# A change to a kernel

A Trainium2 kernel in Tile for eight cores. Each change is traced through the code before it is run; then its result is given, and at the end why.

## The inputs

From the reference program:

~~~python
D_MODEL = 1024
BATCH = 1
SEQ = 1024
DEPTH = 2
HEAD_DIM = 64
N_RWKV_HEADS = 8
D_RWKV = N_RWKV_HEADS * HEAD_DIM
N_DIFF_HEADS = 4
D_DIFF = N_DIFF_HEADS * 2 * HEAD_DIM
DECAY_LORA = 64
AAA_LORA = 64
GATE_LORA = 128
RWKV_COLS = 3 * D_RWKV + DECAY_LORA + AAA_LORA + GATE_LORA
AB_COLS = RWKV_COLS + 3 * D_DIFF
RWKV_GN_EPS = 64e-5
ROPE_THETA = 500000.0
ROPE_DIM = HEAD_DIM // 4
Q_BLOCK = 128
CHUNK = 128
GMLP_GROUPS = 8
D_GMLP = D_MODEL
D_FF = 2816
CONV_W = 3
N_AB = (DEPTH + 1) // 2
N_C = DEPTH // 2
DEEPNORM_ALPHA = (2 * DEPTH) ** 0.25
DEEPNORM_BETA = (8 * DEPTH) ** -0.25
kernel_name = 'hybrid_rwkv7_diffattn_gmlp_convffn'
~~~

The reference program's inputs, by name, type and shape, before any split over the cores:

~~~text
x: bfloat16 [1, 1024, 1024]
ab_w_in: bfloat16 [1, 1024, 3328]
ab_shift_mu: bfloat16 [1, 1792]
ab_w0: bfloat16 [1, 512]
ab_w2: bfloat16 [1, 64, 512]
ab_a0: bfloat16 [1, 512]
ab_a2: bfloat16 [1, 64, 512]
ab_g2: bfloat16 [1, 128, 512]
ab_k_k: bfloat16 [1, 512]
ab_k_a: bfloat16 [1, 512]
ab_r_k: bfloat16 [1, 8, 64]
ab_lnx_g: bfloat16 [1, 512]
ab_lnx_b: bfloat16 [1, 512]
ab_lam_q1: bfloat16 [1, 64]
ab_lam_k1: bfloat16 [1, 64]
ab_lam_q2: bfloat16 [1, 64]
ab_lam_k2: bfloat16 [1, 64]
ab_subln_g: bfloat16 [1, 128]
ab_w_out: bfloat16 [1, 1024, 1024]
c_w_in: bfloat16 [1, 1024, 2048]
c_b_in: bfloat16 [1, 2048]
c_ln_g: bfloat16 [1, 1024]
c_ln_b: bfloat16 [1, 1024]
c_w_s: bfloat16 [1, 8, 128, 128]
c_b_s: bfloat16 [1, 8, 128]
c_w_out: bfloat16 [1, 1024, 1024]
ln1_g: bfloat16 [2, 1024]
ln1_b: bfloat16 [2, 1024]
ffn_w_up: bfloat16 [2, 1024, 5632]
ffn_conv_w: bfloat16 [2, 3, 2816]
ffn_conv_b: bfloat16 [2, 2816]
ffn_w_down: bfloat16 [2, 2816, 1024]
ln2_g: bfloat16 [2, 1024]
ln2_b: bfloat16 [2, 1024]
~~~

## The kernel

This version passes the check below. Parts that the changes do not touch are left out, as marked.

~~~python
import contextlib
import math
import ml_dtypes
import numpy as np
import concourse.bass as bass
from concourse import mybir
from concourse.replica_groups import get_cc_xor_peer_info
BF = mybir.dt.bfloat16
F32 = mybir.dt.float32
AF = mybir.ActivationFunctionType
ALU = mybir.AluOpType
AX = mybir.AxisListType
GROUPS = [list(range(8))]
ALPHA = 4.0 ** 0.25
DECAY_C = math.exp(-0.5)
NCT = 22
# ... lines 17 to 21 left out
def _tables():
    i = np.arange(128)
    j = np.arange(64)
    eye = np.eye(128)
# ... lines 26 to 31 left out
    t["eye"] = eye
# ... lines 33 to 35 left out
    hi = np.float64(np.float32(ALPHA).astype(ml_dtypes.bfloat16))
    t["ahi"] = hi * eye
    t["alo"] = (ALPHA - hi) * eye
# ... lines 39 to 49 left out
    t["eye2"] = two(np.eye(64))
# ... lines 51 to 56 left out
def _rope():
# ... lines 58 to 60 left out
    C = np.ones((128, 1024), np.float32)
    S = np.zeros((128, 1024), np.float32)
# ... lines 63 to 68 left out
def kernel(tc, ins, outs):
# ... lines 70 to 72 left out
    V, S, G, T = nc.vector, nc.scalar, nc.gpsimd, nc.tensor
# ... lines 74 to 80 left out
    es = contextlib.ExitStack()
    with es:
        cp = es.enter_context(tc.sbuf_pool(name="const", bufs=1))
        wp = es.enter_context(tc.sbuf_pool(name="W", bufs=NSLOT))
        kp = es.enter_context(tc.sbuf_pool(name="keep", bufs=1))
# ... lines 86 to 88 left out
        order = [0]
        def slot(name):
            i = order[0] % (NSLOT + 4) - NSLOT
            order[0] += 1
# ... lines 93 to 105 left out
        def load_cols(name, src):
            n = src.shape[1]
            t = slot(name).rearrange("p (k n) -> p k n", n=512)
            v = src.rearrange("(k p) n -> p k n", p=128)
# ... lines 110 to 112 left out
        def load_rows(name, src):
            n = src.shape[0] // 128
            t = slot(name).rearrange("p (k n) -> p k n", n=1024)
            v = src.rearrange("(k p) n -> p k n", p=128)
# ... lines 117 to 120 left out
        def plan(name, fn, src):
            todo.append((name, fn, src))
        def plan_ffn(l):
            for half in range(2):
                for g in range(6):
                    c0 = half * 2816 + g * 512
                    plan(f"up{l}_{half * 6 + g}", load_cols, ins["ffn_w_up"][l][:, c0 : c0 + (512 if g < 5 else 256)])
            for g in range(6):
                plan(f"dn{l}_{g}", load_rows, ins["ffn_w_down"][l][g * 512 : min(2816, g * 512 + 512), :])
        for b in range(2):
            plan(f"wout{b}", load_cols, ins["ab_w_out"][0][:, b * 512 : (b + 1) * 512])
# ... lines 132 to 134 left out
        for b in range(2):
            plan(f"cout{b}", load_cols, ins["c_w_out"][0][:, b * 512 : (b + 1) * 512])
        plan_ffn(1)
        wt = {}
        def more(n=1):
            for _ in range(n):
                if todo:
                    name, fn, src = todo.pop(0)
                    wt[name] = fn(name, src)
        ntab = tab.shape[1]
        tabs = cp.tile([128, ntab], BF, name="tabs_sb")
        eye = cp.tile([128, 128], BF, name="eye")
        S.dma_start(out=eye[:], in_=tab_d[:, 0:128])
        tb = {n: tabs[:, o : o + w] for n, (o, w) in offs.items()}
        ones = cp.tile([128, 128], BF, name="ones")
        V.memset(ones[:], 1.0)
        ohs = cp.tile([128, 8], F32, name="ohs")
        epsc = cp.tile([128, 2], F32, name="epsc")
        V.memset(epsc[:, 0:1], 1e-5)
        V.memset(epsc[:, 1:2], 64e-5)
        recvA = kp.tile([128, 8, 128], BF, name="recvA")
        recvR = kp.tile([128, 8, 64], BF, name="recvR")
        xoT = kp.tile([128, 8, 128], BF, name="xoT")
        gate = kp.tile([128, 512], BF, name="gate")
        par = kp.tile([128, 18], F32, name="par")
        lamc = kp.tile([128, 1], F32, name="lamc")
        lncol = kp.tile([128, 64], F32, name="lncol")
        ccol = [kp.tile([128, 88], F32, name=f"ccol{l}") for l in range(2)]
        sub = kp.tile([128, 128], BF, name="sub")
        with contextlib.ExitStack() as fs:
            fp = fs.enter_context(tc.sbuf_pool(name="front", bufs=1))
            pp = fs.enter_context(tc.psum_pool(name="fps", bufs=2))
            def ps(tag, dt=F32, shape=None):
                return pp.tile(shape or [128, 512], dt, name="ps" + tag, tag=tag)
# ... lines 169 to 209 left out
            HS = (slice(0, 64), slice(64, 128))
# ... lines 211 to 226 left out
            p0 = fs.enter_context(contextlib.ExitStack())
# ... lines 228 to 233 left out
            ET = mybir.EngineType
            es_man = fs.enter_context(contextlib.ExitStack())
            es_man.enter_context(tc.manual_schedule(engines={ET.SP}))
# ... lines 237 to 239 left out
            for i, src in enumerate(
# ... lines 241 to 250 left out
            ):
                (G if i in (0, 6, 7) else nc.sync).dma_start(out=pr64[i : i + 1, :], in_=src)
# ... lines 253 to 258 left out
            for h in range(2):
                pt = ps("ab"[h], BF, [128, 4, 128])
                for k in range(4):
                    kk = h * 4 + k
                    T.transpose(pt[:, k, :], xow[:, kk * 128 : (kk + 1) * 128], eye)
                if h == 0:
                    V.tensor_copy(xoT[:, 0:4, :], pt[:])
                else:
                    S.activation(xoT[:, 4:8, :], pt[:], AF.Copy)
            pq = ps("p", BF, [128, 64])
            T.transpose(pq[:, 8:10], prX[:, :], eye[0:2, 0:2])
            V.tensor_copy(par[:, 8:10], pq[:, 8:10])
            V.tensor_scalar(dv[:, 8:10], par[:, 8:10], -1.0, 1.0, ALU.mult, ALU.add)
            xsend = xoT[:].rearrange("p k t -> p (k t)")
            xdst = [arX[:, h * 4096 : (h + 1) * 4096].rearrange("p (r f) -> p r f", r=8) for h in range(2)]
            with tc.collective(replica_groups=GROUPS, shared_outs=[xdst[0], xdst[1], rcx[:]], sems=3) as cc:
# ... lines 275 to 277 left out
                for k in range(8):
                    T.matmul(px[:, 0:128], lhsT=wx[:, k, :], rhs=xoT[:, k, :], start=(k == 0), stop=(k == 7))
                t1x = gt[:, 0, :]
                S.activation(t1x, px[:, 0:128], AF.Identity, scale=dv[:, 8:9])
                V.scalar_tensor_tensor(snd[:, 1:128], px[:, 0:127], par[:, 8:9], t1x[:, 1:128], ALU.mult, ALU.add)
# ... lines 283 to 289 left out
                pw = ps("y")
                for k in range(6):
                    T.matmul(pw[:], lhsT=wx[:, k % 8, :], rhs=xsend[:, 0:512], start=True, stop=True)
                T.transpose(pq[0:64, 0:8], pr64[:, :], eye[0:8, 0:8])
                T.transpose(pq[64:128, 0:8], pr64[:, :], eye[0:8, 0:8])
# ... lines 295 to 297 left out
                V.tensor_scalar(dv[:, 0:7], par[:, 0:7], -1.0, 1.0, ALU.mult, ALU.add)
# ... lines 299 to 303 left out
                V.tensor_scalar(dv[64:128, 12:13], par[64:128, 4:5], -0.5, 1.0, ALU.mult, ALU.add)
                G.tensor_copy(wk[:, :, 64:128], wk[:, :, 0:64])
                G.tensor_copy(wa[:, 64:128], wa[:, 0:64])
# ... lines 307 to 309 left out
            V.tensor_tensor(rcx[:, 1:8, 0], rcx[:, 1:8, 128], rcx[:, 0:7, 129], ALU.add)
# ... lines 311 to 324 left out
            for i, n in enumerate(["q1", "k1", "q2", "k2"]):
                gsm(out=lam4[:, i, :], in_=ins["ab_lam_" + n][0:1, :].partition_broadcast(128))
            gsm(out=sub[:], in_=ins["ab_subln_g"][0:1, :].partition_broadcast(128))
# ... lines 328 to 330 left out
            for i, n in enumerate(["ln1_g", "ln1_b", "ln2_g", "ln2_b"]):
# ... lines 332 to 334 left out
            p3 = p0.enter_context(tc.sbuf_pool(name="p3", bufs=1))
            SL = [slice(b * 512, (b + 1) * 512) for b in range(2)]
            C8 = [slice(b * 8, b * 8 + 8) for b in range(2)]
            P4 = [slice(b * 4, b * 4 + 4) for b in range(2)]
            B2 = range(2)
            thw = [p3.tile([128, 512], F32, name=f"thw{b}", tag="t1", bufs=3) for b in B2]
            tha = [Xf[:, SL[b]] for b in B2]
            pz = [ps("p") for b in B2]
            pa = [ps("y") for b in B2]
            for b in B2:
                T.matmul(pz[b][:], lhsT=wa[0:64, :], rhs=rcx[0:64, b * 4 : b * 4 + 4, 0:128], start=True, stop=True)
# ... lines 346 to 353 left out
            def e_w(b):
                S.activation(thw[b][:], pz[b][:], AF.Tanh, scale=0.5, bias=dv[:, 1:2])
            def e_scan(b):
                V.tensor_scalar(thw[b][:], thw[b][:], -0.5 * DECAY_C, -0.5 * DECAY_C, ALU.mult, ALU.add)
                V.tensor_tensor_scan(L[b], scm, thw[b][:], 0.0, ALU.mult, ALU.add)
            def e_a(b):
                S.activation(tha[b], pa[b][:], AF.Tanh, scale=0.5, bias=dv[:, 2:3])
            def e_f(b):
                V.tensor_scalar(f[:, SL[b]], tha[b], dv[:, 11:12], dv[:, 12:13], ALU.mult, ALU.add)
            Lv = [L[b].rearrange("p (c t) -> p c t", t=64) for b in B2]
            def e_i(b):
                S.activation(Ei[:, SL[b]], L[b], AF.Exp, scale=-1.0)
# ... lines 366 to 369 left out
            def mix_a(p, i, name, b):
                t1s[name, b] = p3.tile([128, 512], F32, name=f"t1{name}{b}", tag="t1", bufs=3)
                S.activation(t1s[name, b][:], p[b][:], AF.Identity, scale=dv[:, i : i + 1])
            def mix_b(p, muc, name, b, dst, lc):
# ... lines 374 to 378 left out
                else:
                    V.tensor_tensor(dst[:, c0 : c0 + 1], lastc[:, lc : lc + 1], t1[:, 0:1], ALU.add)
                V.scalar_tensor_tensor(dst[:, c0 + 1 : c0 + 512], p[b][:, 0:511], muc, t1[:, 1:512], ALU.mult, ALU.add)
            sq = {}
            pss = {}
            def square(b):
                sq[b] = (raw, Qt)[b][0:64].rearrange("p a b -> p (a b)")
                S.activation(sq[b], KB[0:64, SL[b]], AF.Square)
                pss[b] = ps("p")
                for c in range(4):
                    T.matmul(pss[b][:, c : c + 1], lhsT=sq[b][:, c * 128 : (c + 1) * 128], rhs=ones[0:64, 0:1], start=True, stop=True)
            def inv_norm(b):
                V.tensor_scalar(rr[:, P4[b]], pss[b][:, 0:4], 1e-24, None, ALU.max)
                V.reciprocal(rr[:, P4[b]], rr[:, P4[b]])
                G.tensor_tensor(mkN[:, P4[b], :], tb["off"][:, None, :].to_broadcast([128, 4, 64]), rr[:, P4[b], None].to_broadcast([128, 4, 64]), ALU.mult)
            def k_side(b):
# ... lines 395 to 397 left out
                G.tensor_copy(AD[64:128, SL[b]], AV[0:64, SL[b]])
                G.tensor_tensor(v3(BH[:, SL[b]]), v3(Bt[:, SL[b]]), Ec[:, C8[b], None].to_broadcast([128, 8, 64]), ALU.mult)
# ... lines 400 to 403 left out
            def r_side2(b):
                V.tensor_tensor(v3(RR[0:64, SL[b]]), v3(RV[0:64, SL[b]]), Ep[0:64, C8[b], 1:65], ALU.mult)
                G.tensor_copy(RR[64:128, SL[b]], RR[0:64, SL[b]])
# ... lines 407 to 409 left out
            def bonus(b):
                p = ps("p")
                for c in range(4):
                    T.matmul(p[:, c : c + 1], lhsT=k2c[b][:, c * 128 : (c + 1) * 128], rhs=ones[0:64, 0:1], start=True, stop=True)
                S.activation(bon[:, P4[b]], p[:, 0:4], AF.Copy)
            mp = fs.enter_context(tc.sbuf_pool(name="mid", bufs=1))
            def mtile(name, n=64):
                return mp.tile([128, 8, n], BF, name=name)
# ... lines 418 to 423 left out
            Sst = mp.tile([128, 9, 64], BF, name="Sst")
# ... lines 425 to 431 left out
            def qmm(g, p, *terms):
                for i in range(4):
                    for n, (l, r) in enumerate(terms):
                        for h in range(2):
                            T.matmul(p[HS[h], i, :], lhsT=l(h, g * 4 + i), rhs=r(h, g * 4 + i), start=(n == 0), stop=(n == len(terms) - 1))
            def cmm(g, lt, rt, lo):
                p = p4t(g)
                for c in range(8):
                    T.matmul(p[HS[c % 2], c // 2, :], lhsT=ch(lt, lo, g * 8 + c), rhs=ch(rt, lo, g * 8 + c), start=True, stop=True)
                return p
            q = lambda t, lo=0, n=64: (lambda h, pi: t[HS[h], pi, lo : lo + n])
            eyq = lambda h, pi: eye[HS[h], HS[h]]
            def evac(eng, dst, p):
                if eng == "S":
                    S.activation(dst, p, AF.Copy)
# ... lines 447 to 461 left out
            def s_first(g):
                pf[g] = cmm(g, AV, Bt, 0)
                S.activation(dg[:, GP[g], :], pf[g][:], AF.Copy)
            def s_d(g):
                for i in range(4):
                    c = g * 4 + i
                    V.scalar_tensor_tensor(D[:, c, :], pf[g][:, i, :], rr[:, c : c + 1], tb["blk"], ALU.mult, ALU.mult)
                G.tensor_tensor(N[:, GP[g], :], dg[:, GP[g], :], mkN[:, GP[g], :], ALU.mult)
            def s_dt(g):
                p = p4t(g)
                qmm(g, p, (q(D), eyq))
                S.activation(Dt[:, GP[g], :], p[:], AF.Copy)
            def s_aak(g):
                p = cmm(g, Bt, AD, 1)
                V.tensor_tensor(AakT[:, GP[g], :], p[:], bcm(tb["strict"]), ALU.mult)
            def s_tok(g, src, dst, eng):
                p = ps("ab"[g], BF, [128, 4, 128])
                for i in range(4):
                    c = g * 4 + i
                    T.transpose(p[:, i, :], src[:, c * 128 : (c + 1) * 128], eye)
                evac(eng, dst[:, GP[g], :], p[:])
                if dst is tkA:
                    G.tensor_tensor(X0[:, GP[g], 0:64], tkA[:, GP[g], 0:64], rrb(g, 64), ALU.mult)
# ... lines 485 to 488 left out
            def s_ar(g, lo, dst):
                p = cmm(g, Bt, RR, lo)
                S.activation(raw[:, GP[g], :], p[:], AF.Copy)
                G.tensor_tensor(dst[:, GP[g], :], raw[:, GP[g], :], bcm(tb["incl"]), ALU.mult)
            def s_dg(g):
                for h in range(2):
                    G.tensor_tensor(
                        dg[HS[h], GP[g], :],
                        tb["eye2"][HS[h], None, :].to_broadcast([64, 4, 64]),
# ... lines 498 to 502 left out
            def s_y0(g):
                py[g] = ps("y", F32, [128, 4, 64])
                for c in range(8):
                    h, i = c % 2, c // 2
                    pi, hs = g * 4 + i, HS[h]
                    T.matmul(py[g][hs, i, :], lhsT=ArbT[hs, pi, :], rhs=X[hs, pi, 64:128], start=(c < 2), stop=False)
                    T.matmul(py[g][hs, i, :], lhsT=ArkT[hs, pi, :], rhs=tkA[hs, pi, 64:128], start=False, stop=False)
            def s_m(g):
# ... lines 511 to 514 left out
                for i in range(4):
                    pi = g * 4 + i
                    T.matmul(p[hi_, i, :], lhsT=tkB[lo_, pi, 0:64], rhs=X[lo_, pi, 0:64], start=True, stop=False)
                    T.matmul(p[hi_, i, :], lhsT=eye[lo_, lo_], rhs=dg[lo_, pi, :], start=False, stop=True)
                S.activation(Me[hi_, GP[g], :], p[hi_], AF.Copy)
            def s_pe(g):
# ... lines 521 to 525 left out
                S.activation(Pe[hi_, GP[g], :], p[hi_], AF.Copy)
            def s_mm(g):
# ... lines 528 to 531 left out
                S.activation(MMt[lo_, GP[g], :], p[lo_], AF.Copy)
# ... lines 533 to 540 left out
            def s_qt(g):
                p = p4t(g)
                qmm(g, p, (q(X), q(ArbT)), (eyq, lambda h, pi: RR[HS[h], (2 * pi + h) * 64 : (2 * pi + h) * 64 + 64]))
                S.activation(Qt[:, GP[g], :], p[:], AF.Copy)
            st = mp.tile([128, 8, 6], F32, name="st")
            ag = mp.tile([128, 8, 2], F32, name="ag")
            rst = mp.tile([128, 8], F32, name="rst")
            bb, ynb = D, mkN
            def s_state(pi, eng):
# ... lines 550 to 554 left out
                if eng == "S":
                    T.matmul(p[lo_, :], lhsT=eye[lo_, lo_], rhs=PP[lo_, pi, :], start=True, stop=False)
                    T.matmul(p[lo_, :], lhsT=MMt[lo_, pi, :], rhs=Sst[lo_, pi, :], start=False, stop=True)
                    S.activation(Sst[lo_, pi + 1, :], p[lo_, :], AF.Copy)
                    return
                T.matmul(p[lo_, :], lhsT=MMt[lo_, pi, :], rhs=Sst[lo_, pi, :], start=True, stop=True)
                V.tensor_tensor(Sst[lo_, pi + 1, :], p[lo_, :], PP[lo_, pi, :], ALU.add)
            def s_odd(g):
# ... lines 563 to 568 left out
                V.tensor_tensor(Sst[hi_, g * 4 + i0 : g * 4 + 4, :], p[hi_, i0:4, :], Pe[hi_, g * 4 + i0 : g * 4 + 4, :], ALU.add)
# ... lines 570 to 575 left out
            def s_bb(g):
                G.tensor_tensor(bb[:, GP[g], :], tkA[:, GP[g], 64:128], bon[:, GP[g], None].to_broadcast([128, 4, 64]), ALU.mult)
                G.tensor_tensor(bb[:, GP[g], :], bb[:, GP[g], :], lnx[:, 1:2, :].to_broadcast([128, 4, 64]), ALU.add)
            def s_stats(g):
                for i in range(4):
                    V.bn_stats(st[:, g * 4 + i, :], py[g][:, i, :])
                for i in range(4):
                    V.bn_aggr(ag[:, g * 4 + i, :], st[:, g * 4 + i, :])
            def s_norm():
                S.activation(rst[:], ag[:, :, 1], AF.Sqrt, bias=epsc[:, 1:2])
                V.reciprocal(rst[:], rst[:])
                V.scalar_tensor_tensor(ag[:, :, 1], ag[:, :, 0], -1.0, rst[:], ALU.mult, ALU.mult)
                for i in range(4):
                    V.tensor_scalar(ynb[:, i, :], py[0][:, i, :], ag[:, i, 0:1], rst[:, i : i + 1], ALU.subtract, ALU.mult)
                    c = 4 + i
                    S.activation(ynb[:, c, :], py[1][:, i, :], AF.Identity, scale=rst[:, c : c + 1], bias=ag[:, c, 1:2])
                for g in range(2):
                    gp = GP[g]
                    V.tensor_tensor(ynb[:, gp, :], ynb[:, gp, :], lnx[:, 0:1, :].to_broadcast([128, 4, 64]), ALU.mult)
                    V.tensor_tensor(sendR[:, gp, :], ynb[:, gp, :], bb[:, gp, :], ALU.add)
            mx = mp.tile([128, 16], F32, name="mx")
            nm = mp.tile([128, 8], BF, name="nm")
            rc = mp.tile([128, 8], F32, name="rc")
# ... lines 599 to 614 left out
            def qk_proj(b):
                p = ps("y")
                for k in range(8):
                    T.matmul(p[:], lhsT=wqk[:, k, :], rhs=xcol(k, b * 4, b * 4 + 4), start=(k == 0), stop=(k == 7))
                    if k % 2:
                        yield
                S.activation(qk[:, SL[b]], p[:], AF.Copy)
                py_free[0] += 1
            def rope_half(b):
                pr = ps("p")
                T.matmul(pr[:], lhsT=tb["perm"], rhs=qk[:, SL[b]], start=True, stop=True)
                yield
                V.tensor_tensor(rs2[:, SL[b]], pr[:], rope[:, 1, SL[b]], ALU.mult)
                V.tensor_tensor(qk[:, SL[b]], qk[:, SL[b]], rope[:, 0, SL[b]], ALU.mult)
                yield
                V.tensor_tensor(Qr[0:64, SL[b]], qk[0:64, SL[b]], rs2[0:64, SL[b]], ALU.add)
                V.tensor_tensor(Kr[0:64, SL[b]], qk[64:128, SL[b]], rs2[64:128, SL[b]], ALU.add)
                yield
            def v_proj(b):
                p = ps("y", F32, [128, 4, 128])
                for t in range(4):
                    for k in range(8):
                        T.matmul(p[:, t, :], lhsT=xcol(k, b * 4 + t, b * 4 + t + 1).rearrange("p a t -> p (a t)"), rhs=wvd[:, k, :], start=(k == 0), stop=(k == 7))
                    yield
                S.activation(Va[:, b * 4 : b * 4 + 4, 0:128], p[:], AF.Copy)
                py_free[0] += 1
            def gate_a():
                pg = ps("p")
                for k in range(8):
                    T.matmul(pg[:, 0:128], lhsT=wg[:, k, :], rhs=xoT[:, k, :], start=(k == 0), stop=(k == 7))
                for k in range(8):
                    T.matmul(pg[:, 128:136], lhsT=wg[:, k, :], rhs=xg[k // 4][:, :, k % 4, 127], start=(k == 0), stop=(k == 7))
                more(4)
                yield
                S.activation(gt[:, 0, :], pg[:, 0:128], AF.Identity, scale=dv[:, 9:10])
                V.tensor_tensor(gl[:], pg[:, 128:136], ohs[:], ALU.mult)
# ... lines 651 to 656 stand in the diff
                    p = ps("p", BF, [128, 128])
                    T.transpose(p[:, 0:88], crow[l][:, :], eye[0:88, 0:88])
                    S.activation(ccol[l][:], p[:, 0:88], AF.Copy)
                p = ps("p", BF, [128, 64])
                T.transpose(p[:], lrow[:, :], eye[0:64, 0:64])
                S.activation(lncol[:], p[:], AF.Copy)
                p = ps("p", BF, [128, 64])
                T.transpose(p[:, 0:8], prU[:, :], eye[0:8, 0:8])
                V.tensor_copy(par[:, 10:18], p[:, 0:8])
                lp = gt[:].rearrange("p a (b c) -> p (a b) c", c=64)[:, 0:2, :]
                ls = dv[:, 14:16]
                V.tensor_tensor(lp, lam4[:, 0:4:2, :], lam4[:, 1:4:2, :], ALU.mult)
                V.reduce_sum(ls, lp, axis=AX.X)
                S.activation(ls, ls, AF.Exp)
                V.tensor_tensor(lamc[:], dv[:, 15:16], dv[:, 14:15], ALU.subtract)
                V.tensor_scalar(lamc[:], lamc[:], -0.2, None, ALU.add)
                S.activation(gt[:, 0, :], gt[:, 1, :], AF.Tanh, scale=0.5)
                V.tensor_scalar(gs[:], gt[:, 0, :], 0.5, 0.5, ALU.mult, ALU.add)
                yield
                pg2 = ps("p")
                T.matmul(pg2[:], lhsT=gs[:], rhs=g2[:], start=True, stop=True)
                yield
                S.activation(gate[:], pg2[:], AF.Copy)
            def pieces():
                yield from qk_proj(0)
                yield from both(qk_proj(1), rope_half(0))
                yield from rope_half(1)
                yield from maxes(0)
                yield from both(exps(0), v_proj(0))
                yield from both(maxes(1), v_proj(1))
                yield from gate_a()
                yield from exps(1)
                yield from gate_b()
            def maxes(hq):
                for i in range(hq * 4, hq * 4 + 4):
                    nk = (i + 1) * 128
                    for b in range(2):
                        lo, hi = b * 512, min(nk, b * 512 + 512)
                        if hi <= lo:
                            continue
                        p = ps("p")
                        last = hi == nk
                        T.matmul(p[:, 0 : hi - lo], lhsT=Qr[0:64, i * 128 : (i + 1) * 128], rhs=Kr[0:64, lo:hi], start=True, stop=not last)
                        if last:
                            T.matmul(p[:, hi - lo - 128 : hi - lo], lhsT=eye, rhs=tb["neg_qk"], start=False, stop=True)
                        yield
                        V.reduce_max(mx[:, i + 8 * b : i + 8 * b + 1], p[:, 0 : hi - lo], axis=AX.X)
# ... lines 704 to 708 left out
                for j in range(4):
                    T.matmul(p[64:65, j * 128 : (j + 1) * 128], lhsT=nm[:, i0 + j : i0 + j + 1], rhs=eye, start=True, stop=True)
                yield
                S.activation(Qr[64:65, i0 * 128 : i0 * 128 + 512], p[64:65, :], AF.Copy)
            def exps(hq):
                for j in range(4 * hq + 4):
# ... lines 715 to 719 left out
                    if diag:
                        T.matmul(p[:, 0:128], lhsT=eye, rhs=tb["neg_kq"], start=False, stop=True)
                    yield
                    o = base[j] * 128 + q0 - j * 128
                    S.activation(PTf[:, o : o + n], p[:, 0:n], AF.Exp, scale=0.125)
            def pvs():
                for i in range(8):
# ... lines 727 to 730 left out
                    V.reciprocal(rc[:, i : i + 1], p[:, 128:129])
                    S.activation(sendA[:, i, :], p[:, 0:128], AF.Copy, scale=rc[:, i : i + 1])
                with tc.collective(replica_groups=GROUPS, shared_outs=[recvA[:]], sems=1) as cc:
                    (rsem,) = cc.sems
                    inc = cc.remote_dma_broadcast_einops(recvA[:], sendA[:], remote_sem=rsem, rearrange="R p S f -> S p R f")
                    cc.wait_inc(rsem, inc, acquire=[recvA[:]])
            todo_p = [pieces(), pvs()]
            def fill(n=1, w=0):
                for _ in range(n):
# ... lines 740 to 824 left out
            fill(3)
            for g in R2: s_pe(g)
            for g in R2: s_mm(g)
            fill(3)
            for g in R2: s_pp(g)
            for g in R2: s_qt(g)
            while py_free[0] < 4:
                fill(1)
            for g in R2: s_y0(g)
            for pi in range(4):
                s_state(pi, "S")
                fill(2)
            s_odd(0)
            for pi in range(4, 7):
                s_state(pi, "V")
                fill(2)
            s_out(0)
            s_odd(1)
            fill(1)
            s_out(1)
            s_stats(0)
            s_stats(1)
            fill(100)
            fill(4, 1)
            s_norm()
            fill(100, 1)
            es_man.close()
            with tc.collective(replica_groups=GROUPS, shared_outs=[recvR[:]], sems=1) as cc:
                (rsem,) = cc.sems
                inc = cc.remote_dma_broadcast_einops(recvR[:], sendR[:], remote_sem=rsem, rearrange="R p S f -> S p R f")
                cc.wait_inc(rsem, inc, acquire=[recvR[:]])
        sp = es.enter_context(tc.sbuf_pool(name="tok", bufs=1, reuse_waits="tile"))
        pp = es.enter_context(tc.psum_pool(name="tps", bufs=8))
        def ps(dt=F32, shape=None):
            return pp.tile(shape or [128, 512], dt, name="pt", tag="pt")
        wsT = sp.tile([128, 8, 128], BF, name="wsT")
        rw = sp.tile([33, 8, 128], BF, name="rw")
        lb = sp.tile([33, 1024], BF, name="lb")
        wsr = sp.tile([128, 8, 128], BF, name="wsr")
        bv = sp.tile([1, 1024], BF, name="bv")
        lg = sp.tile([128, 1024], BF, name="lg")
        lnw = sp.tile([128, 2, 1024], BF, name="lnw")
        def late_loads(x):
            G.memset(rw[:], 0.0)
            G.memset(lb[:], 0.0)
            G.memset(lb[32:33, :], 1.0)
            def ld(**k):
                tc.add_manual_dep(
                    nc.sync.dma_start(**k).ins,
                    x.ins.name,
                    mybir.DependencyInfo(mybir.DependencyClass.Sync, mybir.DependencyReason.DATA),
                    reason="behind the exchange",
                )
            ld(out=lb[0:1, :], in_=ins["c_ln_b"][0:1, :])
            ld(out=rw[32:33, :, :], in_=ins["c_b_s"][0:1, :, :])
            ld(out=wsr[:], in_=ins["c_w_s"][0].rearrange("g t s -> t g s"))
            ld(out=bv[:], in_=ins["c_b_in"][0:1, 1024:2048])
            ld(out=lg[:], in_=ins["c_ln_g"][0:1, :].partition_broadcast(128))
            for j, n in enumerate("gb"):
                ld(out=lnw[:, j, :], in_=ins[f"ln2_{n}"][1:2, :].partition_broadcast(128))
        def late_constants():
            for h in range(2):
                p = ps(BF, [128, 4, 128])
                for k in range(4):
                    T.transpose(p[:, k, :], wsr[:, h * 4 + k, :], eye)
                V.tensor_tensor(wsT[:, h * 4 : h * 4 + 4, :], p[:], tb["incl_t"][:, None, :].to_broadcast([128, 4, 128]), ALU.mult)
            for h in range(2):
                p = ps(F32, [128, 4, 128])
# ... lines 893 to 992 stand in the diff
                a01 = mp.tile([128, NCT, 2], F32, name=f"a01{l}")
                cw = ccol[l]
                hs = mp.tile([128, 2 * NCT], BF, name=f"hs{l}")
                hsv = hs[:].rearrange("p (c t) -> p c t", t=2)
# ... lines 997 to 1005 stand in the diff
                    acc = mp.tile([128, 4, 128], F32, name=f"acc{l}_{g}", tag="acc", bufs=2)
                    for c in range(n):
                        ct = g * 4 + c
                        S.activation(acc[:, c, :], p[:, c, :], AF.Identity, scale=cw[:, 44 + ct : 45 + ct], bias=cw[:, 66 + ct : 67 + ct])
                        V.scalar_tensor_tensor(acc[:, c, 2:128], Gt[:, ct, 3:129], cw[:, 22 + ct : 23 + ct], acc[:, c, 2:128], ALU.mult, ALU.add)
                        V.scalar_tensor_tensor(cv[:, ct, 2:128], Gt[:, ct, 2:128], cw[:, ct : ct + 1], acc[:, c, 2:128], ALU.mult, ALU.add)
                    G.tensor_copy(a01[:, g * 4 : g * 4 + n, :], acc[:, 0:n, 0:2])
                hr = mp.tile([128, 8, 2 * NCT], BF, name=f"hr{l}")
                with tc.collective(replica_groups=GROUPS, shared_outs=[hr[:]], sems=1) as cc:
                    (rsem,) = cc.sems
                    inc = cc.remote_dma_broadcast_einops(hr[:], hs[:], remote_sem=rsem, repeat="R p f -> S p R f")
                    cc.wait_inc(rsem, inc, acquire=[hr[:]])
                hm = mp.tile([128, 8, 2 * NCT], F32, name=f"hm{l}", tag="hm")
                V.tensor_tensor(hm[:], hr[:], ohs[:, :, None].to_broadcast([128, 8, 2 * NCT]), ALU.mult)
                with nc.allow_low_precision(reason="one-hot select"):
                    V.reduce_sum(Gt[:, :, 0:2], hm[:].rearrange("p r (c t) -> p c t r", t=2), axis=AX.X)
                for j in range(2):
                    fx = mp.tile([128, NCT, 2], F32, name=f"fx{l}{j}", tag="fx")
                    V.tensor_tensor(fx[:], Gt[:, :, j : j + 2], cw[:, j * 22 : (j + 1) * 22, None].to_broadcast([128, NCT, 2]), ALU.mult)
                    V.tensor_tensor(a01[:] if j == 0 else cv[:, :, 0:2], a01[:], fx[:], ALU.add)
                for g in range(6):
                    n = 4 if g < 5 else 2
                    p = ps(F32, [128, 4, 128])
                    for c in range(n):
                        for k in range(8):
                            T.matmul(p[:, c, :], lhsT=wt[f"up{l}_{g + 6}"][:, k, c * 128 : (c + 1) * 128], rhs=xt[:, k, :], start=(k == 0), stop=(k == 7))
                    more()
                    gs_ = slice(g * 4, g * 4 + n)
                    S.activation(cv[:, gs_, :], cv[:, gs_, :], AF.Silu)
# ... lines 1035 to 1048 stand in the diff
                S.activation(v[:, b * 512 : (b + 1) * 512], p[:], AF.Gelu)
            u = mp.tile([128, 8, 128], BF, name="u")
            for h in range(2):
                p = ps(F32, [128, 4, 128])
                for c in range(4):
                    for k in range(8):
                        T.matmul(p[:, c, :], lhsT=wt[f"cin{h}"][:, k, c * 128 : (c + 1) * 128], rhs=x2[:, k, :], start=(k == 0), stop=(k == 7))
# ... lines 1056 to 1062 stand in the diff
            um = mp.tile([128, 8, 128], BF, name="um")
            for h in range(2):
                p = ps(F32, [128, 4, 128])
                for c in range(4):
                    g = h * 4 + c
# ... lines 1068 to 1084 stand in the diff
                    rank = arm.logical % 8
                    if rank:
                        to = get_cc_xor_peer_info(arm.logical, rank, node_id_4=arm.node_id_4)
                        for b in range(2):
                            cc.remote_dma(fin[b][:, rank, :], x4[b][:], remote_sem=cc.sems[b], pid=to.peer_pid, routing_id=to.peer_routing_id, dma_engine_mask=to.peer_dma_mask)
                    else:
                        n = 0
                        for r in range(1, 8):
                            far = get_cc_xor_peer_info(arm.logical ^ r, r, node_id_4=arm.node_id_4)
                            n += bin(far.peer_dma_mask).count("1")
                        cc.wait_entry_barrier(synchronizes=[f[:] for f in fin])
                        for b in range(2):
                            nc.sync.dma_start(out=ov[:, 0, cols[b]], in_=x4[b][:])
                        for b in range(2):
                            cc.wait_inc(cc.sems[b], n, acquire=[fin[b][:]])
                        for b in range(2):
                            nc.sync.dma_start(out=ov[:, 1:, cols[b]], in_=fin[b][:, 1:, :])
~~~

## The check

Each version is built for the chip and then run in the instruction-level simulator with its race detector on. The run must end, and the outputs must be finite and agree with the reference within bounds. A version can fail by a data race, a semaphore race, a deadlock, NaN or inf, wrong values, a read of memory that it has not written, or a refusal by the build. The simulator fills memory that was never written with NaN and refuses most reads of bytes that still belong to an earlier tile. Tile gives a tile its slot at its first write; tiles of one tag take their slots in the order in which the code first writes them, while other ready work may be reordered; a deadlock over slots is found when the kernel is built. The race detector takes semaphore waits and drains, with what follows from them, as order. Queue order serves between TensorE's matmuls and transposes, except in the row-tile case below; on another engine it does not order a compute instruction's write after an earlier compute instruction's read, whatever the distance. It also counts as data races, when nothing orders them, two engines on one PSUM bank and 32-partition quadrant, reads included; two matmuls from different row tiles of one tiling mode into one bank and quadrant; and two Pool instructions in which different Q7 cores both read or both write the same 16 partitions, the cores being counted from each operand's start partition. A wait on an engine's compute instruction covers its earlier compute instructions. Most reads of SBUF or PSUM bytes last written under another tensor's name are refused, padding included.

## Change 1, to the kernel above

~~~diff
--- before.py
+++ after.py
@@ -651,6 +651,7 @@
                 V.reduce_sum(dv[:, 10:11], gl[:], axis=AX.X)
                 V.scalar_tensor_tensor(gt[:, 1, 1:128], pg[:, 0:127], par[:, 9:10], gt[:, 0, 1:128], ALU.mult, ALU.add)
                 V.scalar_tensor_tensor(gt[:, 1, 0:1], dv[:, 10:11], par[:, 9:10], gt[:, 0, 0:1], ALU.mult, ALU.add)
+                G.tensor_scalar(xoT[:], xoT[:], ALPHA, None, ALU.mult)
                 yield
             def gate_b():
                 for l in range(2):
@@ -893,100 +894,103 @@
                 for k in range(4):
                     T.matmul(p[0:1, k, :], lhsT=ones[:, 0:1], rhs=wsT[:, h * 4 + k, :], start=True, stop=True)
                 V.tensor_copy(rw[0:1, h * 4 : h * 4 + 4, :], p[0:1, :, :])
-        def mean_rstd(src2, name):
+        def rstd(ag):
+            G.tensor_scalar(ag[:, 2:3], ag[:, 1:2], 1e-5, -0.5, ALU.add, ALU.pow)
+        def stats(src2, name):
             st = sp.tile([128, 2, 6], F32, name="lst" + name, tag="lst")
             ag = sp.tile([128, 4], F32, name="lag" + name, tag="lag")
             for b in range(2):
                 V.bn_stats(st[:, b, :], src2(b))
             V.bn_aggr(ag[:, 0:2], st[:])
-            S.activation(ag[:, 2:3], ag[:, 1:2], AF.Sqrt, bias=epsc[:, 0:1])
-            V.reciprocal(ag[:, 2:3], ag[:, 2:3])
+            rstd(ag)
+            return ag
+        def warm(n):
+            pw = ps()
+            for k in range(n):
+                T.matmul(pw[:], lhsT=eye, rhs=xoT[:, 0:4, :], start=True, stop=True)
+        KO = (0, 1, 4, 5, 2, 3, 6, 7)
+        def norm_t(pz, name, aff, scaled=True):
+            g0, b0 = aff
+            ag = stats(half(pz), name)
+            warm(6)
+            zn = sp.tile([128, 4, 256], BF, name="zn" + name, tag="zn")
+            d = sp.tile([128, 8, 128], BF, name="T" + name, tag="T", bufs=3)
+            V.tensor_scalar(zn[:, 0, :], pz[0][:, 0:256], ag[:, 0:1], ag[:, 2:3], ALU.subtract, ALU.mult)
             V.tensor_scalar(ag[:, 3:4], ag[:, 0:1], ag[:, 2:3], -1.0, ALU.mult, ALU.mult)
-            return ag
-        def normed(src2, name):
-            ag = mean_rstd(src2, name)
-            zn = sp.tile([128, 1024], BF, name="zn" + name, tag="zn")
-            V.tensor_scalar(zn[:, 0:512], src2(0), ag[:, 0:1], ag[:, 2:3], ALU.subtract, ALU.mult)
-            S.activation(zn[:, 512:1024], src2(1), AF.Identity, scale=ag[:, 2:3], bias=ag[:, 3:4])
-            return zn
-        def transp(src, name, aff=None, hs=(0, 1)):
-            d = sp.tile([128, 8, 128], BF, name="T" + name, tag="T", bufs=3)
-            for h in hs:
-                p = ps(BF, [128, 4, 128])
-                for k in range(4):
-                    T.transpose(p[:, k, :], src[:, (h * 4 + k) * 128 : (h * 4 + k + 1) * 128], eye)
-                if aff is None:
-                    if h == 0:
-                        V.tensor_copy(d[:, 0:4, :], p[:])
-                    else:
-                        S.activation(d[:, 4:8, :], p[:], AF.Copy)
-                    continue
-                g0, b0 = aff
-                for k in range(4):
-                    kk = h * 4 + k
-                    gc, bc = lncol[:, g0 + kk : g0 + kk + 1], lncol[:, b0 + kk : b0 + kk + 1]
-                    if k % 2 == 0:
-                        V.tensor_scalar(d[:, kk, :], p[:, k, :], gc, bc, ALU.mult, ALU.add)
-                    else:
-                        S.activation(d[:, kk, :], p[:, k, :], AF.Identity, scale=gc, bias=bc)
-            return d
-        def tokmm(xt, res, nk, wsl, done, ks=None):
-            pz = [ps(), ps()]
+            V.tensor_scalar(zn[:, 1, :], pz[0][:, 256:512], ag[:, 0:1], ag[:, 2:3], ALU.subtract, ALU.mult)
+            for b in range(2):
+                S.activation(zn[:, 2 + b, :], pz[1][:, b * 256 : (b + 1) * 256], AF.Identity, scale=ag[:, 2:3], bias=ag[:, 3:4])
+            p = {}
+            for q in (0, 2, 1, 3):
+                p[q] = ps(BF, [128, 2, 128])
+                for j in range(2):
+                    T.transpose(p[q][:, j, :], zn[:, q, j * 128 : (j + 1) * 128], eye)
+            for kk in KO:
+                gc, bc = lncol[:, g0 + kk : g0 + kk + 1], lncol[:, b0 + kk : b0 + kk + 1]
+                if kk < 4 or kk == 7:
+                    V.tensor_scalar(d[:, kk, :], p[kk // 2][:, kk % 2, :], gc, bc, ALU.mult, ALU.add)
+                else:
+                    S.activation(d[:, kk, :], p[kk // 2][:, kk % 2, :], AF.Identity, scale=gc, bias=bc)
+            xs = sp.tile([128, 8, 128], BF, name="xs" + name, tag="xs")
+            G.tensor_scalar(xs[:], d[:], ALPHA, None, ALU.mult)
+            return d, xs
+        def residual(pz, xs):
             for b in range(2):
                 for k in range(4):
-                    for n, a in enumerate(("ahi", "alo")):
-                        T.matmul(pz[b][:, k * 128 : (k + 1) * 128], lhsT=res[:, b * 4 + k, :], rhs=tb[a], start=(k == 0 and n == 0), stop=False)
+                    T.matmul(pz[b][:, k * 128 : (k + 1) * 128], lhsT=xs[:, b * 4 + k, :], rhs=eye, start=(k == 0), stop=False)
+        def tokmm(xt, xs, nk, wsl, done):
+            pz = [ps(), ps()]
+            residual(pz, xs)
             for b in range(2):
-                for i, k in enumerate(ks or range(nk)):
-                    T.matmul(pz[b][:], lhsT=xt[:, k, :], rhs=wsl(k, b), start=False, stop=(i == nk - 1))
+                for k in range(nk):
+                    T.matmul(pz[b][:], lhsT=xt[:, k, :], rhs=wsl(k, b), start=False, stop=(k == nk - 1))
                     if done(k, b):
                         more()
             return pz
         half = lambda pz: (lambda b: pz[b][:])
+        ET = mybir.EngineType
+        es.enter_context(tc.manual_schedule(engines={ET.PE, ET.Activation, ET.DVE}))
         with tc.sbuf_pool(name="mix0", bufs=1, reuse_waits="tile") as mp:
             cat = mp.tile([128, 1024], BF, name="cat")
             catT = mp.tile([128, 8, 128], BF, name="catT")
             od = mp.tile([128, 4, 128], F32, name="od")
             osq = mp.tile([128, 128], F32, name="osq")
             oms = mp.tile([128, 4], F32, name="oms")
+            subc = mp.tile([128, 1], F32, name="subc")
             pz = [ps(), ps()]
-            with tc.manual_schedule(engines={mybir.EngineType.PE, mybir.EngineType.DVE}):
+            residual(pz, xoT)
+            pw = ps()
+            T.matmul(pw[:, 0:1], lhsT=sub[0:1, :], rhs=ones[0:1, 0:1], start=True, stop=True)
+            V.tensor_scalar(subc[:], pw[:, 0:1], 0.8 * math.sqrt(128.0), None, ALU.mult)
+            warm(9)
+            for h in (0, 2):
+                V.scalar_tensor_tensor(od[:, h : h + 2, :], recvA[:, 2 * h + 1 : 2 * h + 4 : 2, :], lamc[:], recvA[:, 2 * h : 2 * h + 3 : 2, :], ALU.mult, ALU.add)
+                for hh in (h, h + 1):
+                    S.activation(osq[:], od[:, hh, :], AF.Square, accum_out=oms[:, hh : hh + 1])
+            gated = V.tensor_tensor(cat[:, 0:512], recvR[:].rearrange("p r f -> p (r f)"), gate[:], ALU.mult)
+            G.tensor_scalar(oms[:], oms[:], 128e-5, -0.5, ALU.add, ALU.pow)
+            ca = lambda k: cat[:, 512 + k * 128 : 512 + (k + 1) * 128]
+            for k in (0, 1):
+                V.tensor_scalar(ca(k), od[:, k, :], oms[:, k : k + 1], None, ALU.mult)
+            for k in (2, 3):
+                S.activation(ca(k), od[:, k, :], AF.Copy, scale=oms[:, k : k + 1])
+            pt = [ps(BF, [128, 4, 128]) for _ in range(2)]
+            for h in range(2):
+                for k in range(4):
+                    T.transpose(pt[h][:, k, :], cat[:, (h * 4 + k) * 128 : (h * 4 + k + 1) * 128], eye)
+            V.tensor_copy(catT[:, 0:2, :], pt[0][:, 0:2, :])
+            S.activation(catT[:, 2:4, :], pt[0][:, 2:4, :], AF.Copy)
+            V.tensor_scalar(catT[:, 4:6, :], pt[1][:, 0:2, :], subc[:], None, ALU.mult)
+            S.activation(catT[:, 6:8, :], pt[1][:, 2:4, :], AF.Copy, scale=subc[:])
+            for h in (0, 1):
                 for b in range(2):
-                    for k in range(4):
-                        for n, a in enumerate(("ahi", "alo")):
-                            T.matmul(pz[b][:, k * 128 : (k + 1) * 128], lhsT=xoT[:, b * 4 + k, :], rhs=tb[a], start=(k == 0 and n == 0), stop=False)
-                pw = ps()
-                for k in range(6):
-                    T.matmul(pw[:], lhsT=xoT[:, k, :], rhs=xoT[:, 0:4, :], start=True, stop=True)
-                V.tensor_scalar(sub[:], sub[:], 0.8, None, ALU.mult)
-                for h in (0, 2):
-                    V.scalar_tensor_tensor(od[:, h : h + 2, :], recvA[:, 2 * h + 1 : 2 * h + 4 : 2, :], lamc[:], recvA[:, 2 * h : 2 * h + 3 : 2, :], ALU.mult, ALU.add)
-                    for hh in (h, h + 1):
-                        S.activation(osq[:], od[:, hh, :], AF.Square, accum_out=oms[:, hh : hh + 1])
-                S.activation(oms[:], oms[:], AF.Sqrt, bias=epsc[:, 0:1], scale=1.0 / 128)
-                gated = V.tensor_tensor(cat[:, 0:512], recvR[:].rearrange("p r f -> p (r f)"), gate[:], ALU.mult)
-                V.reciprocal(oms[:], oms[:])
-                for h in (0, 1):
-                    pt = ps(BF, [128, 4, 128])
-                    if h == 1:
-                        for k in range(4):
-                            V.scalar_tensor_tensor(cat[:, 512 + k * 128 : 512 + (k + 1) * 128], od[:, k, :], oms[:, k : k + 1], sub[:], ALU.mult, ALU.mult)
-                    for k in range(4):
-                        T.transpose(pt[:, k, :], cat[:, (h * 4 + k) * 128 : (h * 4 + k + 1) * 128], eye)
-                    if h == 0:
-                        S.activation(catT[:, 0:4, :], pt[:], AF.Copy)
-                    else:
-                        V.tensor_copy(catT[:, 4:6, :], pt[:, 0:2, :])
-                        S.activation(catT[:, 6:8, :], pt[:, 2:4, :], AF.Copy)
-                    for b in range(2):
-                        for k in range(h * 4, h * 4 + 4):
-                            T.matmul(pz[b][:], lhsT=catT[:, k, :], rhs=wt[f"wout{b}"][:, k, :], start=False, stop=(k == 7))
+                    for k in range(h * 4, h * 4 + 4):
+                        T.matmul(pz[b][:], lhsT=catT[:, k, :], rhs=wt[f"wout{b}"][:, k, :], start=False, stop=(k == 7))
             late_loads(gated)
             more(2)
-            x1 = transp(normed(half(pz), "a"), "x1", (0, 16))
-        def ffn(l, xt, between=None):
-            ET = mybir.EngineType
-            with tc.sbuf_pool(name=f"ffn{l}", bufs=1, reuse_waits="tile") as mp, tc.manual_schedule(engines={ET.PE, ET.Activation, ET.DVE}):
+            x1, x1s = norm_t(pz, "a", (0, 16))
+        def ffn(l, xt, xs, between=None):
+            with tc.sbuf_pool(name=f"ffn{l}", bufs=1, reuse_waits="tile") as mp:
                 Gt = mp.tile([128, NCT, 130], BF, name=f"G{l}")
                 cv = mp.tile([128, NCT, 128], BF, name=f"cv{l}")
                 h = cv
@@ -997,9 +1001,15 @@
                 for g in range(6):
                     n = 4 if g < 5 else 2
                     p = ps(F32, [128, 4, 128])
-                    for c in range(n):
-                        for k in range(8):
-                            T.matmul(p[:, c, :], lhsT=wt[f"up{l}_{g}"][:, k, c * 128 : (c + 1) * 128], rhs=xt[:, k, :], start=(k == 0), stop=(k == 7))
+                    order = [(c, k) for c in range(n) for k in range(8)] if g else [(c, k) for k in KO for c in range(n)]
+                    for c, k in order:
+                        T.matmul(
+                            p[:, c, :],
+                            lhsT=wt[f"up{l}_{g}"][:, k, c * 128 : (c + 1) * 128],
+                            rhs=xt[:, k, :],
+                            start=(k == 0 and (g > 0 or c == 0)),
+                            stop=(k == 7 and (g > 0 or c == n - 1)),
+                        )
                     more()
                     S.activation(Gt[:, g * 4 : g * 4 + n, 2:130], p[:, 0:n, :], AF.Copy)
                     G.tensor_copy(hsv[:, g * 4 : g * 4 + n, :], Gt[:, g * 4 : g * 4 + n, 128:130])
@@ -1035,14 +1045,14 @@
                     V.tensor_tensor(h[:, gs_, :], cv[:, gs_, :], p[:, 0:n, :], ALU.mult)
                 if between:
                     between()
-                return tokmm(h, xt, NCT, lambda k, b: wt[f"dn{l}_{k // 4}"][:, k % 4, b * 512 : (b + 1) * 512], lambda k, b: b == 1 and (k % 4 == 3 or k == NCT - 1))
-        pz = ffn(0, x1, late_constants)
-        x2 = transp(normed(half(pz), "n0"), "x2", (32, 48))
+                return tokmm(h, xs, NCT, lambda k, b: wt[f"dn{l}_{k // 4}"][:, k % 4, b * 512 : (b + 1) * 512], lambda k, b: b == 1 and (k % 4 == 3 or k == NCT - 1))
+        pz = ffn(0, x1, x1s, late_constants)
+        x2, x2s = norm_t(pz, "n0", (32, 48))
         with tc.sbuf_pool(name="mix1", bufs=1, reuse_waits="tile") as mp:
             v = mp.tile([128, 1024], F32, name="v")
             for b in range(2):
                 p = ps()
-                for k in range(8):
+                for k in KO:
                     T.matmul(p[:], lhsT=x2[:, k, :], rhs=wt[f"cin{2 + b}"][:, k, :], start=(k == 0), stop=False)
                 T.matmul(p[:], lhsT=ones[0:1, :], rhs=bv[0:1, b * 512 : (b + 1) * 512], start=False, stop=True)
                 more()
@@ -1056,7 +1066,7 @@
                 more()
                 for c in range(4):
                     S.activation(u[:, h * 4 + c, :], p[:, c, :], AF.Gelu, bias=par[:, 10 + h * 4 + c : 11 + h * 4 + c])
-            ag = mean_rstd(lambda b: v[:, b * 512 : (b + 1) * 512], "v")
+            ag = stats(lambda b: v[:, b * 512 : (b + 1) * 512], "v")
             vn = mp.tile([128, 1024], BF, name="vn")
             V.tensor_scalar(vn[:], v[:], ag[:, 0:1], ag[:, 2:3], ALU.subtract, ALU.mult)
             V.tensor_tensor(vn[:], vn[:], lg[:], ALU.mult)
@@ -1068,17 +1078,24 @@
                     T.matmul(p[:, c, :], lhsT=vn[:, g * 128 : (g + 1) * 128], rhs=wsT[:, g, :], start=True, stop=False)
                     T.matmul(p[:, c, :], lhsT=lb[:, g * 128 : (g + 1) * 128], rhs=rw[:, g, :], start=False, stop=True)
                 V.tensor_tensor(um[:, h * 4 : h * 4 + 4, :], u[:, h * 4 : h * 4 + 4, :], p[:], ALU.mult)
-            pz = tokmm(um, x2, 8, lambda k, b: wt[f"cout{b}"][:, k, :], lambda k, b: k == 7)
-            x3 = transp(normed(half(pz), "c"), "x3", (8, 24))
-        pz = ffn(1, x3)
-        zn = normed(half(pz), "n1")
+            pz = tokmm(um, x2s, 8, lambda k, b: wt[f"cout{b}"][:, k, :], lambda k, b: k == 7)
+            x3, x3s = norm_t(pz, "c", (8, 24))
+        pz = ffn(1, x3, x3s)
         with tc.sbuf_pool(name="finp", bufs=1, reuse_waits="tile") as mp:
-            x4 = [mp.tile([128, 512], BF, name=f"x4{b}") for b in range(2)]
-            fin = [mp.tile([128, 8, 512], BF, name=f"fin{b}") for b in range(2)]
-            cols = [slice(b * 512, (b + 1) * 512) for b in range(2)]
-            for b in range(2):
-                V.tensor_tensor(x4[b][:], zn[:, cols[b]], lnw[:, 0, cols[b]], ALU.mult)
-                V.tensor_tensor(x4[b][:], x4[b][:], lnw[:, 1, cols[b]], ALU.add)
+            CUT = (0, 256, 1024)
+            cols = [slice(CUT[b], CUT[b + 1]) for b in range(2)]
+            x4 = [mp.tile([128, c.stop - c.start], BF, name=f"x4{b}") for b, c in enumerate(cols)]
+            fin = [mp.tile([128, 8, c.stop - c.start], BF, name=f"fin{b}") for b, c in enumerate(cols)]
+            ag = stats(half(pz), "n1")
+            V.tensor_scalar(x4[0][:], pz[0][:, 0:256], ag[:, 0:1], ag[:, 2:3], ALU.subtract, ALU.mult)
+            V.tensor_scalar(ag[:, 3:4], ag[:, 0:1], ag[:, 2:3], -1.0, ALU.mult, ALU.mult)
+            S.activation(x4[1][:, 0:256], pz[0][:, 256:512], AF.Identity, scale=ag[:, 2:3], bias=ag[:, 3:4])
+            S.activation(x4[1][:, 256:768], pz[1][:], AF.Identity, scale=ag[:, 2:3], bias=ag[:, 3:4])
+            V.tensor_tensor(x4[0][:], x4[0][:], lnw[:, 0, cols[0]], ALU.mult)
+            V.tensor_tensor(x4[0][:], x4[0][:], lnw[:, 1, cols[0]], ALU.add)
+            for lo, hi in ((0, 256), (256, 768)):
+                V.tensor_tensor(x4[1][:, lo:hi], x4[1][:, lo:hi], lnw[:, 0, 256 + lo : 256 + hi], ALU.mult)
+                V.tensor_tensor(x4[1][:, lo:hi], x4[1][:, lo:hi], lnw[:, 1, 256 + lo : 256 + hi], ALU.add)
             ov = out[0].rearrange("(r p) f -> p r f", p=128)
             with tc.collective(replica_groups=GROUPS, shared_outs=[f[:] for f in fin], sems=2) as cc:
                 for arm in tc.SwitchCoreId([mybir.EngineType.Pool, mybir.EngineType.SP]):
~~~

### Trace

1. Hunks in order.
 - gate_a: a Pool in-place multiply of `xoT` by ALPHA (bf16, [128,8,128], pool "keep").
 - Helpers: `rstd` (Pool add and pow), `stats`, `warm`, `norm_t` with new tag "xs" (bufs 1), tag "zn" reshaped to [128,4,256], `residual` with `eye` in place of `ahi`/`alo`.
 - One `manual_schedule` over PE, Activation and DVE for the whole tail.
 - mix0: `subc` through a K=1 matmul, sqrt and reciprocal replaced by Pool pow, the gain `sub` moved after the transposes.
 - ffn: takes `xs`; group 0 of the up projection runs k-outer in order `KO`.
 - mix1: `KO`, `stats`, `x2s`, `x3s`.
 - finp: columns cut at 256 instead of 512; x4 and fin resized.

2. In-place `G.tensor_scalar(xoT[:], xoT[:], ALPHA, ...)`. Who still needs unscaled values? The printed readers are the px matmuls, `pw` with `xsend`, and the gate matmuls `rhs=xoT[:, k, :]` earlier in the same generator; the send reads it too. The gate matmuls precede the multiply in code, so the tile history gives the write a wait on PE. Attention and RWKV projections read `xcol`/`xg`, received copies. `pieces()` runs gate_a once, so there is one scaling. The send lines at 283 to 289 are left out; a remote DMA's source read is an access that must be tracked, since ffn's `hs` is likewise a source whose bytes are given back when the ffn pool closes. No printed line breaks this. Pool touches only SBUF here, from partition 0.

3. Is the residual still ALPHA·x? Formerly x·ahi + x·alo; now bf16(ALPHA·x)·eye. ALPHA is sqrt(2), and one bf16 rounding costs at most about 0.4 % per element, of the size already paid by bf16 activations. In mix0 `residual(pz, xoT)` comes after gate_a, since `fill(100)` drains the generators. In `norm_t`, `xs` is d·ALPHA, the same role. Values stay close.

4. Accumulation bits in `residual`: for b=0, k=0 `start=True` clears the bank's bits and writes columns 0:128. For k=1, 2, 3 the bits are clear, so they overwrite. The Trainium skill's PSUM page states that a matmul without the first flag overwrites where the bit is clear. The later `start=False` matmuls on all 512 columns add. Correct for b=1, in its own bank, too.

5. Up projection, g=0: order is k=0 with c=0..3, k=1 with c=0..3, then 4, 5, 2, 3, 6, 7. Start holds only at (c=0,k=0); (1,0), (2,0), (3,0) find clear bits and overwrite. Were `start=(k==0)` kept for each c, the second start would clear c=0's bits, and its k=1 term would overwrite; the condition `g > 0 or c == 0` prevents exactly that. Stop falls on (3,7), the last one. For g=3 each c finishes its eight k before the next c's start; g=5 has n=2 with the same pattern.

6. The name `order`: `slot` reads the kernel's `order[0]`, and `more()` is called right after the loop. Would slot see tuples? The assignment is inside `def ffn`, so it is local there; `slot` keeps the closure's list. Likewise `q` and `p` in `norm_t` are local, and `half`, `xoT`, `ET` and `KO` exist before the first call.

7. `norm_t` indexing. zn quarters 0 and 1 come from pz[0] columns 0:256 and 256:512, quarters 2 and 3 from pz[1]. The transpose of quarter q, half j gives feature block 2q+j. The read `p[kk // 2][:, kk % 2, :]` gives for kk=5 quarter 2, half 1: correct. The affine columns g0+kk match the old ones. All eight d blocks are written before `xs` and the matmuls read them. ag[:, 3:4] is written before ACT uses it as bias; for "v" column 3 is neither written nor read.

8. PSUM slots: tag "pt", 8 banks. In mix0: pz 2, pw, warm's pw, pt 2, then warm's pw, then p[0], p[2], p[1], p[3]: 11 first writes. The ninth needs a release: the first pw is released by the `subc` read, warm's by its own matmuls, pt by the catT copies, and pz by the stats and zn reads. Each precedes the p transposes in program order, so fixed engine order closes no cycle. p[3] waits at worst for work already written earlier.

9. Bank conflicts: pt[0] is read by V (0:2) and S (2:4); p[3] by S for kk=6 and V for kk=7; in finp pz[0] by V (0:256) and S (256:512). These are one-tile pairs of engines in one bank, which Tile's bank tracking serializes, reads included. Different p tiles occupy different banks because PSUM tiles are padded to one bank, so PE may write p[2] beside a DVE read of p[0].

10. SBUF tags. "xs" bufs 1: x1s is last read by ffn0's residual; x2s is written only after ffn0's pz is complete. x2s is last read in tokmm for cout, before x3s. "T" has 3 slots for three tiles. "zn" and "lag" have their last reads before the next first write. No slot cycle. Growth is 2 KiB for xs plus a small subc; x4 remains 512+1536 bytes and fin 8·(512+1536)=16 KiB, so the total is small and cannot be formed here.

11. Subln arithmetic. oms holds the sum of squares; (sum+128e-5)^-0.5 is 1/(sqrt(128)·sqrt(mean+1e-5)). `subc` is sub·0.8·sqrt(128), restoring the scale. `T.matmul(pw[:, 0:1], lhsT=sub[0:1, :], rhs=ones[0:1, 0:1])` puts sub's feature f on partition f. catT blocks 4..7 hold features of one head on partitions, so the per-partition multiply matches the old multiply along the free dim. sub was filled by DMA in the front. catT[4:6] by V and [6:8] by S both use it.

12. Pool pow: operands `ag` and `oms` are fp32 SBUF at partition 0 with immediates, so no PSUM operand reaches Pool. Var is nonnegative and 1e-5 is added first, so no NaN. The Trainium skill does not say whether Pool takes pow; no printed line refuses it, and this remains a residual risk.

13. `warm`: eye and `xoT[:, 0:4, :]` are both written, output 512 fp32 is one bank, and nothing reads it. All writes are PE's from full-array tiles, so queue order serves. The K=1 matmul is in another tile, whose DVE read is waited on before reuse.

14. Whole-tail manual order: does any listed engine wait on its own later instruction? Mix1 order is v matmuls, Gelu, u matmuls, Gelu, stats on v, vn, um, cout. Every consumer follows its producer. The weight loads through `more()` keep their places and counts: two after wout, one per cin group, and the tokmm condition unchanged. The load bodies' engine lines are left out. The contexts are left in the order manual schedule, then pools.

15. finp: x4[1][:, 0:256] takes pz[0][:, 256:512], and 256:768 takes pz[1]. lnw slices 256:512 and 512:1024 match. `remote_dma` moves equal shapes per b: [128,256] and [128,768]. n counts mask bits per sender, independent of row width, with one semaphore per b. fin[:, 0, :] is never read, and output columns tile 0:1024 exactly.

16. Weighing: no definite fault appears. The riskiest new access is the in-place scaling of xoT, closed by the gate matmuls standing before it and by `residual(pz, xoT)` after. Remaining doubts are Pool pow and the core switch under manual schedule, both build matters. The forecast is that the version passes.

Verdict before the run: it passes the check (chance of passing: 82 in 100).

### Result

The version was refused by the build.

~~~text
AssertionError: tensor_scalar on nc.gpsimd: op0=add and op1=pow must each be one of bypass, add, subtract, mult, max, min, is_equal, is_gt, is_ge, is_le, is_lt, the Pool engine's TENSOR_SCALAR op set (neuron-cc: NCC_IXCG966 "Instruction engine check failed (Pool)"; a bit-vector op pair is a Vector-engine-only form there, NCC_IBIR766). not_equal and the bit-vector ops run on nc.vector.tensor_scalar; divide, pow, mod and abs_max on neither engine's tensor_scalar
~~~

## Trying a fix

The build refuses a `tensor_scalar` on `nc.gpsimd` with op0=add and op1=pow. `pow` is absent from Pool's listed set, and the message says that neither engine's `tensor_scalar` takes it. Two added lines have that pair: the one in `rstd` (1e-5, -0.5) and the one on `oms` (128e-5, -0.5). The message names no tensor, so both must go. Step 12 left this open as a risk. Moving them to `nc.vector` would meet the same refusal. A repair can supply the inverse root by other means: ScalarE `Sqrt` with `epsc`, then `V.reciprocal`, as the passing kernel did. For `oms`, scale 1/128 with bias 1e-5 gives 1/sqrt(mean + 1e-5), larger by sqrt(128) than the refused form, so `subc` must lose its factor `math.sqrt(128.0)`. The other two added Pool `tensor_scalar` lines use only `mult`.

~~~diff
--- before.py
+++ after.py
@@ -896,5 +896,6 @@
                 V.tensor_copy(rw[0:1, h * 4 : h * 4 + 4, :], p[0:1, :, :])
         def rstd(ag):
-            G.tensor_scalar(ag[:, 2:3], ag[:, 1:2], 1e-5, -0.5, ALU.add, ALU.pow)
+            S.activation(ag[:, 2:3], ag[:, 1:2], AF.Sqrt, bias=epsc[:, 0:1])
+            V.reciprocal(ag[:, 2:3], ag[:, 2:3])
         def stats(src2, name):
             st = sp.tile([128, 2, 6], F32, name="lst" + name, tag="lst")
@@ -962,5 +963,5 @@
             pw = ps()
             T.matmul(pw[:, 0:1], lhsT=sub[0:1, :], rhs=ones[0:1, 0:1], start=True, stop=True)
-            V.tensor_scalar(subc[:], pw[:, 0:1], 0.8 * math.sqrt(128.0), None, ALU.mult)
+            V.tensor_scalar(subc[:], pw[:, 0:1], 0.8, None, ALU.mult)
             warm(9)
             for h in (0, 2):
@@ -969,5 +970,6 @@
                     S.activation(osq[:], od[:, hh, :], AF.Square, accum_out=oms[:, hh : hh + 1])
             gated = V.tensor_tensor(cat[:, 0:512], recvR[:].rearrange("p r f -> p (r f)"), gate[:], ALU.mult)
-            G.tensor_scalar(oms[:], oms[:], 128e-5, -0.5, ALU.add, ALU.pow)
+            S.activation(oms[:], oms[:], AF.Sqrt, bias=epsc[:, 0:1], scale=1.0 / 128)
+            V.reciprocal(oms[:], oms[:])
             ca = lambda k: cat[:, 512 + k * 128 : 512 + (k + 1) * 128]
             for k in (0, 1):
~~~

No `pow` remains in a printed line, and both replacements are forms that the passing kernel built. ScalarE and VectorE are in manual order; each square root follows its statistics and each reciprocal precedes its readers, so no cycle arises. The patch adds no tile or PSUM bank. What the refusal may have hidden is the rest of the change: the PSUM slot order, the in-place scaling of `xoT`, and the core switch inside the manual schedule. These keep the chance below certainty. Chance of passing: 76 in 100.

The patched version passed the check.

The run confirms that the refusal is gone and that the outputs stay within bounds; the patched version was not run on a chip. No run tested the three hunks singly. The patch cures the fault and adds no barrier; its roots and reciprocals now take places in the fixed orders of ScalarE and VectorE. It gives up one part of the change: the inverse root no longer runs on Pool. No other printed line needs mending.

## Why change 1 failed

The deciding rule is the builder's, known here from the refusal: on Pool, `tensor_scalar` takes an op pair only when each op is in its set. Before the change no printed line used that instruction on `G`, and the roots ran on `S` with the reciprocals on `V`. In traced order the mix0 line precedes the first call of `rstd`, so it is likely the one refused.

On a chip. The build refuses this version, so no program exists and nothing reaches a chip.

The trace in hindsight. Step 12 failed. It tested memory, partition and NaN for the Pool power, then said "no printed line refuses it, and this remains a residual risk". That took legality from the absence of a printed objection. The kernel before the change gave a warning: its printed lines form each inverse root with `AF.Sqrt` and `V.reciprocal` and never use `ALU.pow`, while its printed Pool compute ops are copies, memsets, adds and multiplies. That does not prove refusal, since the op set is a rule of the builder. Step 16 named the power only as a remaining doubt, behind the scaling of `xoT`, and forecast a pass.

A smaller slip of wording: step 10 says that x4 "remains 512+1536 bytes", but that split is new; only the total is unchanged, 512+1536 against 1024+1024 bytes.

To carry over. When a change moves arithmetic to Pool's `tensor_scalar`, check each ALU op against the set that instruction accepts on that engine; pow is outside it, and by the message outside VectorE's `tensor_scalar` as well, and an op that the passing kernel never uses there should lower the chance of passing rather than count as a footnote.
